# A change to a kernel

A Trainium2 kernel in raw Bass. Each change is traced through the code before it is run; then its result is given, and at the end why.

## The reference

~~~python
import jax, jax.numpy as jnp
from jax import lax
import numpy as np
D_MODEL = 1024
BATCH = 1
SEQ = 256
DEPTH = 2
N_MEM = 256
POOL_WINDOWS = (2, 4, 8, 16)
N_POOL_GROUPS = 4
POOL_WIDTH = D_MODEL // 2
POOL_GROUP = POOL_WIDTH // N_POOL_GROUPS
CONV_WIDTH = D_MODEL // 2
CONV_K = 3
N_XHEADS = 4
XHEAD_DIM = D_MODEL // N_XHEADS
D_FF = 2816
N_EXPERTS = 8
TOP_K = 2
D_FF_EXPERT = 3584
EPS = 1e-6
N_DENSE = (DEPTH + 1) // 2
N_MOE = DEPTH // 2
IN_WIDTH = POOL_WIDTH + 3 * CONV_WIDTH + 2 * D_MODEL
kernel_name = "hybrid_pool_shortconv_xattn_moe"
def rmsnorm(x, g):
    xf = x.astype(jnp.float32)
    y = xf * lax.rsqrt(jnp.mean(xf * xf, axis=-1, keepdims=True) + EPS)
    return (y * g.astype(jnp.float32)).astype(x.dtype)
def pool_mixer(u, w_group, scale):
    s = u.shape[1]
    uf = u.astype(jnp.float32)
    pos1 = jnp.arange(1, s + 1, dtype=jnp.float32)[None, :, None]
    outs = []
    for g, w in enumerate(POOL_WINDOWS):
        ug = uf[..., g * POOL_GROUP:(g + 1) * POOL_GROUP]
        cs = jnp.cumsum(ug, axis=1)
        lag = jnp.pad(cs, ((0, 0), (w, 0), (0, 0)))[:, :s]
        mean = (cs - lag) / jnp.minimum(pos1, float(w))
        outs.append(mean - ug)
    p = jnp.stack(outs, axis=2).astype(u.dtype)
    y = jnp.einsum('bsgc,gcd->bsgd', p, w_group)
    return y.reshape(u.shape) * scale
def short_conv(z, conv_w):
    s = z.shape[1]
    zp = jnp.pad(z, ((0, 0), (CONV_K - 1, 0), (0, 0)))
    y = conv_w[0] * zp[:, 0:s]
    for k in range(1, CONV_K):
        y = y + conv_w[k] * zp[:, k:k + s]
    return y
def cross_attention(h, mem_n, wq, wk, wv, wo):
    b, s, _ = h.shape
    m = mem_n.shape[1]
    q = (h @ wq).reshape(b, s, N_XHEADS, XHEAD_DIM)
    k = (mem_n @ wk).reshape(b, m, N_XHEADS, XHEAD_DIM)
    v = (mem_n @ wv).reshape(b, m, N_XHEADS, XHEAD_DIM)
    sc = jnp.einsum('bshd,bmhd->bhsm', q, k).astype(jnp.float32) * (XHEAD_DIM ** -0.5)
    p = jax.nn.softmax(sc, axis=-1).astype(v.dtype)
    o = jnp.einsum('bhsm,bmhd->bshd', p, v).reshape(b, s, D_MODEL)
    return o @ wo
def swiglu(h, wg, wu, wd):
    return (jax.nn.silu(h @ wg) * (h @ wu)) @ wd
def moe_ffn(h, w_router, wg, wu, wd):
    b, s, d = h.shape
    hf = h.reshape(b * s, d)
    logits = (hf @ w_router).astype(jnp.float32)
    topv, topi = lax.top_k(logits, TOP_K)
    wts = jax.nn.softmax(topv, axis=-1)
    gate = jnp.sum(jax.nn.one_hot(topi, N_EXPERTS, dtype=jnp.float32) * wts[..., None], axis=1)
    out = jnp.zeros_like(hf)
    for e in range(N_EXPERTS):
        out = out + gate[:, e:e + 1].astype(hf.dtype) * swiglu(hf, wg[e], wu[e], wd[e])
    return out.reshape(b, s, d)
def setup_inputs(seed: int = 0) -> dict:
    key = jax.random.key(seed)
    ks = jax.random.split(key, 32)
    f32 = jnp.float32
    def nrm(k, shape, fan_in):
        return jax.random.normal(k, shape, f32) * (fan_in ** -0.5)
    def gain(k, shape):
        return 1.0 + 0.05 * jax.random.normal(k, shape, f32)
    return {
        "x": jax.random.normal(ks[0], (BATCH, SEQ, D_MODEL), f32),
        "mem": jax.random.normal(ks[1], (BATCH, N_MEM, D_MODEL), f32),
        "g_mix": gain(ks[2], (DEPTH, D_MODEL)),
        "w_in": nrm(ks[3], (DEPTH, D_MODEL, IN_WIDTH), D_MODEL),
        "w_pool_group": nrm(ks[4], (DEPTH, N_POOL_GROUPS, POOL_GROUP, POOL_GROUP), POOL_GROUP),
        "pool_scale": gain(ks[5], (DEPTH, POOL_WIDTH)),
        "w_pool_out": nrm(ks[6], (DEPTH, POOL_WIDTH, D_MODEL), POOL_WIDTH),
        "conv_w": nrm(ks[7], (DEPTH, CONV_K, CONV_WIDTH), CONV_K),
        "w_conv_out": nrm(ks[8], (DEPTH, CONV_WIDTH, D_MODEL), CONV_WIDTH),
        "w_mix_out": nrm(ks[9], (DEPTH, D_MODEL, D_MODEL), D_MODEL),
        "g_xattn": gain(ks[10], (DEPTH, D_MODEL)),
        "g_mem": gain(ks[11], (DEPTH, D_MODEL)),
        "w_xq": nrm(ks[12], (DEPTH, D_MODEL, D_MODEL), D_MODEL),
        "w_xk": nrm(ks[13], (DEPTH, D_MODEL, D_MODEL), D_MODEL),
        "w_xv": nrm(ks[14], (DEPTH, D_MODEL, D_MODEL), D_MODEL),
        "w_xo": nrm(ks[15], (DEPTH, D_MODEL, D_MODEL), D_MODEL),
        "g_ffn": gain(ks[16], (DEPTH, D_MODEL)),
        "w_ff_gate": nrm(ks[17], (N_DENSE, D_MODEL, D_FF), D_MODEL),
        "w_ff_up": nrm(ks[18], (N_DENSE, D_MODEL, D_FF), D_MODEL),
        "w_ff_down": nrm(ks[19], (N_DENSE, D_FF, D_MODEL), D_FF),
        "w_router": nrm(ks[20], (N_MOE, D_MODEL, N_EXPERTS), D_MODEL),
        "w_e_gate": nrm(ks[21], (N_MOE, N_EXPERTS, D_MODEL, D_FF_EXPERT), D_MODEL),
        "w_e_up": nrm(ks[22], (N_MOE, N_EXPERTS, D_MODEL, D_FF_EXPERT), D_MODEL),
        "w_e_down": nrm(ks[23], (N_MOE, N_EXPERTS, D_FF_EXPERT, D_MODEL), D_FF_EXPERT),
        "g_final": gain(ks[24], (D_MODEL,)),
    }
def reference(x, mem, g_mix, w_in, w_pool_group, pool_scale, w_pool_out, conv_w, w_conv_out, w_mix_out,
              g_xattn, g_mem, w_xq, w_xk, w_xv, w_xo, g_ffn, w_ff_gate, w_ff_up, w_ff_down,
              w_router, w_e_gate, w_e_up, w_e_down, g_final):
    o_c = POOL_WIDTH
    o_b = o_c + CONV_WIDTH
    o_u = o_b + CONV_WIDTH
    o_g = o_u + CONV_WIDTH
    for l in range(DEPTH):
        h = rmsnorm(x, g_mix[l])
        z = h @ w_in[l]
        u_pool = z[..., :o_c]
        c_gate = z[..., o_c:o_b]
        b_gate = z[..., o_b:o_u]
        u_conv = z[..., o_u:o_g]
        gates = jax.nn.sigmoid(z[..., o_g:].astype(jnp.float32)).astype(x.dtype)
        y_pool = pool_mixer(u_pool, w_pool_group[l], pool_scale[l]) @ w_pool_out[l]
        y_conv = (b_gate * short_conv(c_gate * u_conv, conv_w[l])) @ w_conv_out[l]
        merged = gates[..., :D_MODEL] * y_pool + gates[..., D_MODEL:] * y_conv
        x = x + merged @ w_mix_out[l]
        h = rmsnorm(x, g_xattn[l])
        mem_n = rmsnorm(mem, g_mem[l])
        x = x + cross_attention(h, mem_n, w_xq[l], w_xk[l], w_xv[l], w_xo[l])
        h = rmsnorm(x, g_ffn[l])
        if l % 2 == 0:
            i = l // 2
            x = x + swiglu(h, w_ff_gate[i], w_ff_up[i], w_ff_down[i])
        else:
            i = l // 2
            x = x + moe_ffn(h, w_router[i], w_e_gate[i], w_e_up[i], w_e_down[i])
    return rmsnorm(x, g_final)
_drawn_inputs = setup_inputs
def setup_inputs(seed=0):
    import zlib
    import numpy as np
    out = dict(_drawn_inputs(seed))
    spreads = {}
    factors = {'g_xattn': 3.273, 'g_mem': 2.887}
    for name, (base, spread) in spreads.items():
        noise = np.random.default_rng([zlib.crc32(name.encode()), seed]).standard_normal(out[name].shape)
        drawn = base * np.exp(spread * noise) if base else spread * noise
        out[name] = __import__('jax').numpy.asarray(drawn.astype(out[name].dtype))
    for name, factor in factors.items():
        out[name] = (out[name] * factor).astype(out[name].dtype)
    return out
~~~

## The kernel

This version passes the check below. Parts that the changes do not touch are left out, as marked.

~~~python
import concourse.bass as bass
from concourse import mybir
F32 = mybir.dt.float32
F32R = mybir.dt.float32r
I32 = mybir.dt.int32
ALU = mybir.AluOpType
ACT = mybir.ActivationFunctionType
AX_X = mybir.AxisListType.X
P = 128
EPS = 1e-6
UNIT = 2048
RAW = 6
SPL = 3
SG = 3
CAP = 32 * SG
LOW = 32 * (SG - 1)
BIG = 3.0e38
HP = P // 2
QP = P // 4
FIRST = 7
# ... lines 21 to 24 left out
ROUNDS = 2
def trunk(nc, a, out):
    SEQ, D = a["x"].shape[1:]
    DEPTH = a["w_in"].shape[0]
    NT, KD = SEQ // P, D // P
    HALF = D // 2
    NG = HALF // P
    DFF = a["w_ff_gate"].shape[2]
    NE, DFE = a["w_e_gate"].shape[1], a["w_e_gate"].shape[3]
    NH = 4
    HD = D // NH
    C = 512
    WIDE = (512, 384)
    OVER = ROUNDS * NE
    COLS = NE - 1 + OVER + 1
    WINDOWS = (2, 4, 8, 16)
    PAD = max(WINDOWS)
    CK = a["conv_w"].shape[1]
    FH = DFF // 2
# ... lines 44 to 49 stand in the diff
        for k in range(0, kts, per):
            units.append((w, k, min(per, kts - k), col, cols))
    def add_square(w, chunks=(0, 1)):
# ... lines 53 to 79 left out
    U0 = len(units)
# ... lines 81 to 87 left out
    place_of = {}
    def place(name, shape, dt, where=None):
        size = 4
        for s in shape[1:]:
            size *= s
        if where is None:
            where = at["top"]
            at["top"] += (size + 63) // 64 * 64
        place_of[name] = where
        return nc.alloc_sbuf_tensor_at(name, shape, dt, offset=where)
# ... lines 98 to 102 left out
    kT = place("kT", [P, KD, SEQ], F32)
# ... lines 104 to 118 left out
    ring, ring_end = moe_top + 8192, at["top"]
    ident = place("ident", [P, P], F32)
# ... lines 121 to 127 left out
    rstd = place("rstd", [P, NORMS, NT], F32)
    mhalf = place("minus_half", [P, NT], F32)
    mx = place("max_s", [P, DEPTH, NH, NT], F32)
# ... lines 131 to 137 stand in the diff
    xm = place("mem_norm", [P, NT, D], F32, sc + 24576)
    rows = place("const_rows", [P, P], F32, sc + 8192)
    cg = place("c_gateT", [P, NG, SEQ], F32, sc)
    bg = place("b_gateT", [P, NG, SEQ], F32, sc + 4096)
    up = place("u_pool_pad", [P, NG, PAD + SEQ], F32, sc + 8192)
# ... lines 143 to 152 left out
    hg = place("h_tok", [P, NT, D], F32, place_of["kT"])
    m0 = moe_top
    def moe(name, shape, dt, region):
        t = place(name, shape, dt, region[0])
        n = 4
        for s in shape[1:]:
            n *= s
        region[0] += (n + 63) // 64 * 64
        assert region[0] <= region[1], name
        return t
    work = [m0, m0 + 6144]
    fixed = [m0 + 6144, m0 + 8192]
    small = [place_of["w_group"], place_of["w_group"] + 2048]
# ... lines 166 to 172 stand in the diff
    ones = moe("ones", [P, P], F32, fixed)
    wr2 = moe("w_rout_parts", [P, KD, 2 * NE], F32R, fixed)
    rev = moe("rev_index", [P, NT, NE], F32, small)
    rt = [moe(f"route{i}", [P, NT, NE], F32, small) for i in range(6)]
    rc = [moe(f"route_c{i}", [P, NT], F32, small) for i in range(9)]
    lgt = moe("logits", [P, NT, NE], F32, small)
    pos = moe("rank", [P, NT, NE], F32, small)
    gate = moe("gate", [P, NT, NE], F32, small)
    posv = moe("rank_of_visit", [P, NT, COLS], F32, small)
    gatev = moe("gate_of_visit", [P, NT, COLS], F32, small)
    above, within = [moe(f"rank_{n}", [P, NT, NE], F32, small) for n in ("above", "within")]
# ... lines 184 to 186 left out
    e_iota = moe("expert_iota", [P, NE], F32, tables)
    rank_of = moe("rank_of_visit_no", [P, NE], F32, tables)
    by_load = moe("rank_by_load", [P, NE], F32, tables)
    eid = moe("expert_of_visit", [P, NE], I32, tables)
    nvis = moe("last_visit", [P, 1], I32, tables)
    gc = moe("gate_slot", [P, 1], F32, tables)
    first_silu = moe("first_silu", [P, 1], F32, tables)
# ... lines 194 to 204 stand in the diff
    TURN = len(order)
    order += [("gate", 1, k) for k in range(4, KD)] + [("up", 1, k) for k in range(KD)]
    order += [("down", 0, k) for k in range(2, 8)] + [("down", 1, k) for k in range(4)]
    BODY = len(order)
    def first_of(w, g):
        return order.index((w, g, 0))
# ... lines 211 to 222 left out
    def covered(i):
        other = range(TURN, BODY) if i < TURN else range(TURN)
        return max(n for n in other if span[n][0] < span[i][1])
    names = """const_loaded mem_loaded mem_t1_loaded x_loaded wpg_loaded wrt_loaded gbc_loaded setup_done
        consts_done consts_used hi_ready lo_ready unit_used sumsq_ready rstd_ready xn_ready tp_done hi_evac
# ... lines 228 to 235 stand in the diff
        ctx.enter_context(nc.sbuf_tensor("arena", [P, arena_size // 4], F32))
        ps = ctx.enter_context(nc.psum_tensor("ps", [P, 8, 512], F32))
        s = {n: ctx.enter_context(nc.semaphore(n)) for n in names}
        raw_loaded = [ctx.enter_context(nc.semaphore(f"raw_loaded{i}")) for i in range(RAW)]
        moe_loaded = [ctx.enter_context(nc.semaphore(f"moe_loaded{i}")) for i in range(BODY)]
# ... lines 241 to 247 left out
        def bank(b):
            return ps[:, b, :]
# ... lines 250 to 254 left out
            return t[:, 0:nk * nn].rearrange("p (k n) -> p k n", k=nk)
        def cols(ap, c):
# ... lines 257 to 264 stand in the diff
        def groups_of(v):
            return SG - 1 if isinstance(v, int) and v in LIGHT else SG
        def landed(v):
            return every(v, 16, 16)
# ... lines 269 to 274 left out
        with nc.Block() as block:
            @block.sync
            def _(sp):
                def load_unit(u):
                    w, k, nk, col, nn = units[u]
                    if u >= RAW:
                        sp.wait_ge(s["lo_ready"], u - RAW + 1)
# ... lines 282 to 285 left out
                sp.dma_start(xm[:, 0, :], mem_rows[:, 0, :]).then_inc(s["mem_loaded"], 16)
                sp.dma_start(xm[:, 1:, :], mem_rows[:, 1:, :]).then_inc(s["mem_t1_loaded"], 16)
# ... lines 288 to 296 left out
                sp.dma_start(x[:], a["x"][0].rearrange("(t p) d -> p t d", p=P)).then_inc(s["x_loaded"], 16)
                load_unit(2)
# ... lines 299 to 304 stand in the diff
                        sp.dma_start(xm[:], mem_rows).then_inc(s["mem_loaded"], 16)
                        sp.wait_ge(s["group_done"], 1)
                        sp.dma_start(wpg[:], a["w_pool_group"][1].rearrange("g c d -> c g d")).then_inc(s["wpg_loaded"], 16)
                    load_unit(u)
                sp.wait_ge(s["merged_ready"], 2 * DEPTH)
                sp.dma_start(gbc[:], a["g_ffn"][1:2, :].broadcast_to([P, D])).then_inc(s["gbc_loaded"], 16)
                def load_expert_unit(i, e):
                    w, g, k = order[i]
                    if w == "down":
                        r, n = WIDE[g] // P, words(i) // D
                        q, part = divmod(k, r // n)
                        r0 = 4 * WIDE[0] * g + q * WIDE[g]
                        src = a["w_e_down"][0][bass.ds(e, 1), r0:r0 + WIDE[g], :].rearrange("e (p r) n -> p (e r) n", r=r)
                        src = src[:, part * n:(part + 1) * n, :]
                        dst = unit_t[i][:].rearrange("p (r n) -> p r n", n=D)
                    else:
                        c0 = 4 * WIDE[0] * g
                        src = a["w_e_" + w][0][bass.ds(e, 1), k * P:(k + 1) * P, c0:c0 + 4 * WIDE[g]].rearrange("e p n -> p e n")
                        dst = unit_t[i][:].rearrange("p (r n) -> p r n", r=1)
                    sp.dma_start(dst, src).then_inc(moe_loaded[i], 16)
# ... lines 325 to 333 stand in the diff
                        sp.wait_ge(s["unit_used"], mix_start[-1])
                    elif 3 <= block < 7:
                        sp.wait_ge(s["lo_ready"], U0 - RAW + block - 3 + 1)
                    elif block == 7:
                        sp.wait_ge(s["scores_done"], NH * DEPTH)
                    elif block == 8:
                        sp.wait_ge(s["o_done"], NH * DEPTH)
                    elif 12 <= block < 14:
                        sp.wait_ge(s["lo_ready"], U0 - 2 + block - 12 + 1)
                    elif 14 <= block < 20:
                        sp.wait_ge(s["unit_used"], U0 - SPL + (block - 14) // 2 + 1)
                    elif block == 20:
                        sp.wait_ge(s["unit_used"], U0)
                left = 0
                for i in range(TURN):
# ... lines 349 to 351 left out
                    load_expert_unit(i, FIRST)
                for i in range(TURN, BODY):
                    ring_wait(i, 0)
# ... lines 355 to 368 stand in the diff
            @block.gpsimd
            def _(pool):
                chain = [0]
                def link(ins):
                    chain[0] += 1
                    ins.then_inc(s["pool_chain"], 1)
                    pool.wait_ge(s["pool_chain"], chain[0])
                link(pool.memset(ident[:], 0.0))
                link(pool.affine_select(out=ident[:], in_=ident[:], compare_op=ALU.not_equal, fill=1.0, base=0,
                                        pattern=[[-1, P]], channel_multiplier=1))
                link(pool.memset(mhalf[:], -0.5))
                link(pool.iota(inv[:, :, :], pattern=[[0, NG], [1, PAD]], base=1, channel_multiplier=0,
# ... lines 381 to 386 stand in the diff
                    pool.wait_ge(s["sumsq_ready"], parts)
                    link(pool.tensor_tensor(sst[:, n, 0, :], ss[:, n, 0, :], ss[:, n, 1, :], ALU.add))
                    link(pool.tensor_scalar(sst[:, n, 1, :], sst[:, n, 0, :], 1.0 / D, EPS, ALU.mult, ALU.add))
                    pool.tensor_tensor(rstd[:, n, :], sst[:, n, 1, :], mhalf[:], ALU.pow).then_inc(s["rstd_ready"], 1)
                def pads(u_first):
                    pool.wait_ge(s["unit_used"], u_first + 1)
# ... lines 393 to 404 left out
                link(pool.iota(rev[:, :, :], pattern=[[0, NT], [-1, NE]], base=NE, channel_multiplier=0,
                               allow_small_or_imprecise_dtypes=True))
# ... lines 407 to 412 stand in the diff
                          allow_small_or_imprecise_dtypes=True)
                for v, r in enumerate(RANK_OF_VISIT):
                    link(pool.memset(rank_of[:, v:v + 1], float(r)))
                root(7, 32)
                def over_e(r):
                    return r.unsqueeze(1).to_broadcast([P, NE, NE])
                less, at_visit, prod = table
                count, key, cap, eidf, over, any_over, none_over = row
# ... lines 421 to 429 left out
                def total(dst, m):
                    link(pool.tensor_tensor(m[:, :, 0:4], m[:, :, 0:4], m[:, :, 4:8], ALU.add))
                    link(pool.tensor_tensor(m[:, :, 0:2], m[:, :, 0:2], m[:, :, 2:4], ALU.add))
                    link(pool.tensor_tensor(dst, m[:, :, 0], m[:, :, 1], ALU.add))
# ... lines 434 to 462 left out
                pool.wait_ge(s["s_ready"], 1)
# ... lines 464 to 466 left out
                for t in range(NT):
                    per_visit(posv[:, t, 0:NE], within[:, t, :])
                fill_columns(posv, float(CAP), above[:]).then_inc(s["table_ready"], 1)
                pool.wait_ge(s["gate_ready"], 1)
# ... lines 471 to 476 stand in the diff
                def copy(dst, src, scale=1.0):
                    return act.activation(dst, src, ACT.Copy, scale=scale)
                def split_to(u):
                    while p.u <= min(u, U0 - 1):
                        n = p.u
                        act.wait_ge(raw_loaded[n % RAW], 16 * (n // RAW + 1))
                        if n >= SPL:
                            act.wait_ge(s["unit_used"], n - SPL + 1)
                        size = units[n][2] * units[n][4]
                        copy(whi[n % SPL][:, 0:size], raw[n % RAW][:, 0:size]).then_inc(s["hi_ready"], 1)
# ... lines 487 to 504 left out
                def evac_norm(dst, row, lo=0, hi=KD // 2):
                    for kk in range(lo, hi):
                        act.wait_ge(s["tp_done"], p.q + 1)
                        src = bank(6 + p.q % 2).rearrange("p (k t) -> p k t", k=2)
# ... lines 509 to 548 left out
                for l in range(DEPTH):
# ... lines 550 to 659 left out
                    if l == 0:
# ... lines 661 to 667 left out
                        for f in range(2):
                            for i, (c0, n) in enumerate(FCH):
# ... lines 670 to 678 left out
                                copy(Fh[:, 4 * i:4 * i + nf, :], st2[i % 2][:, 0:nf, :]).then_inc(s["hi_evac"], 1)
# ... lines 680 to 689 left out
                        copy(cols(vv, 0), pair(p.c).rearrange("p (t n) -> p t n", t=NT)).then_inc(pair_free[p.c % 3], 1)
                        p.c += 1
                def gathered(v):
# ... lines 693 to 715 stand in the diff
                def act_t_copy(g, v, n_groups):
                    w = n_groups * WIDE[g]
                    act.wait_ge(s["t_done"], every(v, NG2, g + 1))
# ... lines 719 to 725 stand in the diff
                act.wait_ge(s["sel_ready"], 1)
                act.activation(rc[3][:], rc[2][:], ACT.Exp).then_inc(s["exp2_done"], 1)
                act.activation(first_silu[:], mhalf[:, 0:1], ACT.Silu)
                gathered(0)
                act.wait_ge(s["zero_done"], 1)
# ... lines 731 to 734 left out
                last = act.value_load(nvis[0:1, 0:1], min_val=NE - 1, max_val=NE - 1 + OVER)
# ... lines 736 to 740 left out
            def _(dve):
                p = At()
                chain = [0]
                def link(ins):
                    chain[0] += 1
                    ins.then_inc(s["dve_chain"], 1)
                    dve.wait_ge(s["dve_chain"], chain[0])
# ... lines 748 to 989 left out
                def first_max(src, top, hot, tmp, r):
                    link(dve.tensor_reduce(top[:], src, AX_X, ALU.max))
                    for t in range(NT):
                        last = dve.scalar_tensor_tensor(out=tmp[:, t, :], in0=src[:, t, :], scalar=top[:, t:t + 1],
# ... lines 994 to 996 left out
                    for t in range(NT):
                        last = dve.tensor_scalar(hot[:, t, :], rev[:, t, :], r[:, t:t + 1], None, ALU.is_equal)
                    link(last)
                first_max(lg, rc[0], rt[0], rt[1], rc[4])
                link(dve.scalar_tensor_tensor(out=rt[2][:], in0=rt[0][:], scalar=-BIG, in1=lg, op0=ALU.mult, op1=ALU.add))
                first_max(rt[2][:], rc[1], rt[3], rt[1], rc[5])
                dve.tensor_tensor(rt[4][:], rt[0][:], rt[3][:], ALU.add).then_inc(s["hot_ready"], 1)
# ... lines 1004 to 1036 stand in the diff
                    n = WIDE[g]
                    dve.wait_ge(s["unit_used"], every(v, BODY, U0 + end_of("up", g)))
                    dve.wait_ge(s["silu_ready"], every(v, NG2, g + 1))
# ... lines 1040 to 1068 stand in the diff
                link(dve.reciprocal(rc[5][:], rc[4][:]))
                link(dve.tensor_tensor(rc[6][:], rc[3][:], rc[5][:], ALU.mult))
                for t in range(NT):
                    last = dve.tensor_scalar(rt[5][:, t, :], rt[3][:, t, :], rc[6][:, t:t + 1], None, ALU.mult)
# ... lines 1073 to 1080 left out
                last = dve.value_load(nvis[0:1, 0:1], min_val=NE - 1, max_val=NE - 1 + OVER)
# ... lines 1082 to 1085 left out
            def _(pe):
# ... lines 1087 to 1093 left out
                def chunk_t(n_units, xs, ready, between=None):
                    take_pair()
                    o = tiles_of(p.c)
                    for j in range(n_units):
# ... lines 1098 to 1100 left out
                        for k in range(nk):
                            ready(k0 + k)
                            for d in range(nn // P):
                                for n, (wi, xi) in enumerate(PASSES):
                                    first = j == 0 and k == 0 and n == 0
                                    last = j == n_units - 1 and k == nk - 1 and n == 2
# ... lines 1107 to 1346 left out
                pe.matmul(bank(1)[:, 0:2 * NE], ones[:], both, start=True, stop=True).then_inc(s["count_done"], 1)
                def gather(n):
                    pe.wait_ge(s["s_ready"], n)
                    for k in range(KD):
                        o = bank(3 + k // 4)[:, (k % 4) * P:(k % 4 + 1) * P]
                        for t in range(NT):
                            ins = pe.matmul(o, hg[:, t, k * P:(k + 1) * P], S[:, t, :], start=t == 0, stop=t == NT - 1)
                        if k % 4 == 3:
                            ins.then_inc(s["g_done"], 1)
                def unit_landed(i, v):
                    pe.wait_ge(moe_loaded[i], landed(v))
                def gate_up(i, v, n_groups):
                    w_name, g, k = order[i]
                    n = WIDE[g]
                    b0 = 3 if w_name == "up" else 0
# ... lines 1362 to 1369 stand in the diff
                    if w_name == "gate" and g == 0 and k % 4 == 0:
                        pe.wait_ge(s[f"he{k // 4}_ready"], every(v, 1, 1))
# ... lines 1372 to 1376 left out
                    ins.then_inc(s["unit_used"], 1)
                def act_t_(g, v, n_groups):
                    pe.wait_ge(s["act_ready"], every(v, NG2, g + 1))
# ... lines 1380 to 1382 left out
                    ins.then_inc(s["t_done"], 1)
                def down(i, v, n_groups):
                    _, g, part = order[i]
# ... lines 1386 to 1391 stand in the diff
                    for k in range(n):
                        for h in range(n_groups):
                            lhs = aT[g][:, h * r + b0 + k, q0 * QP:(q0 + 1) * QP]
                            for q in range(4):
                                ins = pe.matmul(o[q * QP:(q + 1) * QP, h * 256:(h + 1) * 256], lhs,
                                                w[:, k, q * 256:(q + 1) * 256],
# ... lines 1398 to 1439 stand in the diff
                    visit(v)
                visit(last, groups_of(NE - 1), more=False)
        PIECES = [(c, t) for t in range(NT) for c in range(2)]
        with nc.Block() as block:
            @block.scalar
            def _(act):
                used = groups_of(NE - 1) * QP
# ... lines 1447 to 1449 left out
                ins.then_inc(s["tail_y32"], 1)
                for c, done in enumerate(("tail_y32", "tail_y32d")):
                    act.wait_ge(s[done], 1)
                    act.activation(yh[0:used, c * C:(c + 1) * C], y32[0:used, c * C:(c + 1) * C], ACT.Copy, scale=gc[0:used, 0:1]
                                   ).then_inc(s["tail_y"], 1)
                for n, (c, t) in enumerate(PIECES):
                    act.wait_ge(s["tail_x"], n + 1)
                    act.activation(xn[:, t, c * C:(c + 1) * C], x[:, t, c * C:(c + 1) * C], ACT.Square,
                                   accum_out=ss[:, 8, c, t:t + 1]).then_inc(s["tail_ss"], 1)
# ... lines 1459 to 1462 left out
            def _(dve):
                used = groups_of(NE - 1) * QP
# ... lines 1465 to 1473 left out
                for n, (c, t) in enumerate(PIECES):
                    dve.wait_ge(s["tail_sc"], n + 1)
                    xs = x[:, t, c * C:(c + 1) * C]
                    dve.tensor_tensor(xs, xs, bank(n), ALU.add).then_inc(s["tail_x"], 1)
# ... lines 1478 to 1526 left out
~~~

## The check

Each version is built for the chip and then run in the instruction-level simulator with its race detector on. The run must end, and the outputs must be finite and agree with the reference within bounds. A version can fail by a data race, a semaphore race, a deadlock, NaN or inf, wrong values, a read of memory that it has not written, or a refusal by the build. The simulator fills memory that was never written with NaN and refuses most reads of bytes that still belong to an earlier tile.

## Change 1, to the kernel above

~~~diff
--- before.py
+++ after.py
@@ -44,6 +44,10 @@
     FT = FH // P
     FCH = [(c, min(C, FH - c)) for c in range(0, FH, C)]
     assert NT == 2 and KD == 8 and NG == 4 and DEPTH == 2 and FH % P == 0 and DFE == 4 * sum(WIDE)
+    h_rows_dram = nc.dram_tensor("h_by_visit", [COLS * CAP, D], F32, kind="Internal").ap()
+    y_rows_dram = nc.dram_tensor("y_by_visit", [COLS * CAP, D], F32, kind="Internal").ap()
+    h_visit = h_rows_dram.rearrange("(v r) d -> v r d", r=CAP)
+    y_visit = y_rows_dram.rearrange("(v r) d -> v r d", r=CAP)
     units = []
     def add_units(w, kts, col, cols):
         per = UNIT // cols if cols == C else 4
@@ -131,7 +135,7 @@
     nmx = place("neg_max", [P, DEPTH, NH, NT], F32)
     sm = place("sum_s", [P, DEPTH, NH, NT], F32)
     rs = place("rsum_s", [P, DEPTH, NH, NT], F32)
-    place("act_tok1", [P, C], F32)
+    zeros = place("act_tok1", [P, C], F32)
     assert at["top"] <= nc.sbuf_usable_end, (at["top"], nc.sbuf_usable_end)
     arena_size = at["top"] - nc.sbuf_base
     xn = place("x_norm", [P, NT, D], F32, sc)
@@ -166,7 +170,8 @@
     tables = [place_of["act_tok1"], place_of["act_tok1"] + 2048]
     late = [place_of["a_hi"], place_of["a_hi"] + 8192]
     act_t = moe("act_tok", [P, SG * WIDE[0]], F32, work)
-    y32 = place("y_slots", [P, D], F32, m0)
+    hrow = place("h_slot_rows", [P, D], F32, place_of["kT"])
+    y32 = place("y_slots", [P, D], F32, place_of["kT"] + 4096)
     gbc = place("g_rows", [P, D], F32, m0)
     iota = moe("iota_slots", [P, P], F32, fixed)
     tri = moe("strict_upper", [P, P], F32, fixed)
@@ -194,11 +199,20 @@
     he = moe("h_slots", [P, KD, CAP], F32, late)
     S = moe("sel_tok", [P, NT, P], F32, late)
     ST = moe("sel_slot", [P, SEQ], F32R, late)
+    visit_no, visit_of, own_row, over_row = [moe(f"row_part{i}", [P, NE], F32, late) for i in range(4)]
+    row_in, row_over = [moe(f"row_of_pick{i}", [P, NT, NE], F32, late) for i in range(2)]
+    row_of = moe("row_of", [P, 2, NT], F32, late)
+    before_last = moe("before_last", [P, 2, NT], F32, late)
+    pick_gate = moe("gate_of_pick", [P, 2, NT], F32, late)
+    h_row = moe("h_row_index", [P, 2, NT], I32, late)
+    y_row = moe("y_row_index", [P, 2, NT], I32, late)
     yh = place("y_hi", [P, D], F32R, place_of["mem_hi"])
     yl = place("y_lo", [P, D], F32R, place_of["mem_hi"] + 4096)
     aT = [place("actT", [P, SG * WIDE[0] // P, P], F32, place_of["mem_lo"]),
           place("actT_end", [P, SG * WIDE[1] // P, P], F32, m0)]
     gfin = place("g_final_rows", [P, D], F32, ring)
+    picked = place("y_of_pick", [P, 2, NT, D], F32, ring + 6144)
+    PICKED_UNIT = 25
     order = []
     order += [("gate", 0, k) for k in range(KD)] + [("up", 0, k) for k in range(KD)]
     order += [("gate", 1, k) for k in range(4)] + [("down", 0, k) for k in range(2)]
@@ -228,8 +242,8 @@
         pads_ready pooled_ready group_done conv_ready yc_ready merged_f merged_ready scores_done max_ready
         exp_done probs_ready o_done o_ready ff_ready dve_chain pool_chain wrh_ready wrl_ready
         x_half count_done hg_ready logits_done hot_ready gatev_ready sel_ready rank_done exp2_done visits_ready count_ready eid_ready table_ready gate_ready
-        zero_done t_done g_done sc_done ts_done silu_ready he0_ready he1_ready yact_done ydve_done yhi_ready act_ready
-        actT_ready y_ready xadd_done st_ready s_ready tail_y32 tail_y32d tail_y tail_yl tail_sc tail_x tail_ss tail_r
+        zero_done h_zeroed h_stored h_loaded y_stored row_done picked_loaded pick_ready t_done g_done ts_done silu_ready he0_ready he1_ready yact_done ydve_done act_ready
+        actT_ready st_ready s_ready last_s_ready tail_y32 tail_y32d tail_y tail_yl tail_sc tail_x tail_ss tail_r
         tail_xg tail_o tail_o1 gfin_loaded stored""".split()
     import contextlib
     with contextlib.ExitStack() as ctx:
@@ -257,8 +271,8 @@
             return ap[:, :, c * C:(c + 1) * C]
         NG2 = len(WIDE)
         T_AFTER = (end_of("up", 0) + 1, end_of("up", 1) + 1)
-        SCATTER_AFTER, SCATTER_BANKS = 2, (3, 4, 6, 7)
-        ST_AFTER = first_of("up", 0) - 1
+        ST_AFTER = first_of("up", 1) - 1
+        Y_AFTER = TURN + 3
         GATHER_AFTER = BODY - 2
         def every(v, per, n):
             return v * per + n
@@ -299,6 +313,10 @@
                 load_unit(3)
                 sp.dma_start(wpg[:], a["w_pool_group"][0].rearrange("g c d -> c g d")).then_inc(s["wpg_loaded"], 16)
                 sp.dma_start(wrt[:], a["w_router"][0].rearrange("(k p) e -> p k e", p=P)).then_inc(s["wrt_loaded"], 16)
+                sp.wait_ge(s["setup_done"], 1)
+                for v in (NE - 1, COLS - 1):
+                    sp.dma_start(h_visit[v, 0:LOW, :].rearrange("r (c n) -> (r c) n", n=C), zeros[:]).then_inc(s["h_zeroed"], 16)
+                sp.dma_start(y_visit[COLS - 1, 0:LOW, :].rearrange("r (c n) -> (r c) n", n=C), zeros[:]).then_inc(s["y_stored"], 16)
                 for u in range(4, U0):
                     if u == q_start[0] + 4:
                         sp.wait_ge(s["merged_ready"], 2)
@@ -325,9 +343,24 @@
                 def ring_wait(i, v):
                     n = covered(i) - (BODY if i < TURN else 0)
                     sp.wait_ge(s["unit_used"], every(v, BODY, U0 + n + 1))
-                def load(e, v):
+                def load_rows(v, n_groups):
+                    sp.wait_ge(s["h_stored"], 16 * 2 * NT)
+                    n = n_groups * QP
+                    src = h_visit[bass.ds(v, 1), 0:n, :].rearrange("v r d -> r (v d)")
+                    sp.dma_start(hrow[0:n, :], src).then_inc(s["h_loaded"], 16)
+                def store_rows(v, n_groups):
+                    for done in ("yact_done", "ydve_done"):
+                        sp.wait_ge(s[done], every(v, 1, 0))
+                    n = n_groups * QP
+                    dst = y_visit[bass.ds(v - 1, 1), 0:n, :].rearrange("v r d -> r (v d)")
+                    sp.dma_start(dst, y32[0:n, :]).then_inc(s["y_stored"], 16)
+                def load(e, v, n_groups=SG, after_groups=SG):
                     for i in range(BODY):
                         ring_wait(i, v)
+                        if i == 0:
+                            load_rows(v, n_groups)
+                        elif i == Y_AFTER:
+                            store_rows(v, after_groups)
                         load_expert_unit(i, e)
                 def trunk_left(block):
                     if block == 1:
@@ -355,14 +388,15 @@
                     load_expert_unit(i, FIRST)
                 sp.wait_ge(s["eid_ready"], 1)
                 for v in range(1, NE - 1):
-                    load(sp.value_load(eid[0:1, v:v + 1], min_val=0, max_val=NE - 1), v)
+                    load(sp.value_load(eid[0:1, v:v + 1], min_val=0, max_val=NE - 1), v,
+                         groups_of(v), groups_of(v - 1))
                 sp.wait_ge(s["visits_ready"], 1)
                 last = sp.value_load(nvis[0:1, 0:1], min_val=NE - 1, max_val=NE - 1 + OVER)
                 with sp.If(last > NE - 1):
                     for r in range(ROUNDS):
                         with sp.Fori(0, NE) as e:
                             load(e, e + (NE - 1 + r * NE))
-                load(sp.value_load(eid[0:1, NE - 1:NE], min_val=0, max_val=NE - 1), last)
+                load(sp.value_load(eid[0:1, NE - 1:NE], min_val=0, max_val=NE - 1), last, groups_of(NE - 1))
                 sp.wait_ge(s["unit_used"], every(last, BODY, U0 + TURN + 1))
                 sp.dma_start(gfin[:], a["g_final"].rearrange("(a d) -> a d", a=1).broadcast_to([P, D])
                              ).then_inc(s["gfin_loaded"], 16)
@@ -381,6 +415,7 @@
                                allow_small_or_imprecise_dtypes=True))
                 for g, w in enumerate(WINDOWS):
                     link(pool.tensor_scalar(inv[:, g, :], inv[:, g, :], float(w), None, ALU.min))
+                link(pool.memset(zeros[:], 0.0))
                 pool.memset(rows[ROWS:, :], 0.0).then_inc(s["setup_done"], 1)
                 pool.wait_ge(s["setup_done"], 1)
                 def root(n, parts):
@@ -407,6 +442,8 @@
                 link(pool.memset(ones[:], 1.0))
                 link(pool.affine_select(out=tri[:], in_=ones[:], compare_op=ALU.is_gt, fill=0.0, base=0,
                                         pattern=[[1, P]], channel_multiplier=-1))
+                pool.wait_ge(s["h_zeroed"], 16 * 2)
+                pool.wait_ge(s["y_stored"], 16)
                 pool.memset(iota[:, CAP:], -float(NE * SEQ))
                 pool.memset(gc[:], 0.0).then_inc(s["setup_done"], 1)
                 pool.iota(e_iota[:, :], pattern=[[1, NE]], base=0, channel_multiplier=0,
@@ -471,6 +508,55 @@
                 for t in range(NT):
                     per_visit(gatev[:, t, 0:NE], gate[:, t, :])
                 fill_columns(gatev, 0.0, gate[:]).then_inc(s["gatev_ready"], 1)
+                pool.wait_ge(s["gatev_ready"], 1)
+                def over_t(r):
+                    return r[:].unsqueeze(1).to_broadcast([P, NT, NE])
+                link(pool.tensor_copy(visit_no[:], e_iota[:]))
+                link(pool.tensor_scalar(visit_no[:, NE - 1:NE], any_over[:, 0:1], float(OVER), float(NE - 1), ALU.mult, ALU.add))
+                link(pool.tensor_tensor(prod[:], at_visit[:].rearrange("p v e -> p e v"), over_e(visit_no[:]), ALU.mult))
+                total(visit_of[:], prod)
+                link(pool.tensor_scalar(own_row[:], visit_of[:], float(CAP), -1.0, ALU.mult, ALU.add))
+                link(pool.tensor_scalar(over_row[:], e_iota[:], float(CAP), float((NE - 1) * CAP - 1), ALU.mult, ALU.add))
+                link(pool.tensor_scalar(row_over[:], above[:], float(CAP), float((NE - 1) * CAP), ALU.is_gt, ALU.mult))
+                link(pool.tensor_tensor(row_over[:], row_over[:], above[:], ALU.add))
+                link(pool.tensor_tensor(row_over[:], row_over[:], over_t(over_row), ALU.add))
+                link(pool.tensor_tensor(row_in[:], pos[:], over_t(own_row), ALU.add))
+                link(pool.tensor_tensor(row_over[:], row_over[:], row_in[:], ALU.subtract))
+                link(pool.tensor_scalar(within[:], above[:], 0.0, None, ALU.is_gt))
+                link(pool.tensor_tensor(row_over[:], row_over[:], within[:], ALU.mult))
+                link(pool.tensor_tensor(row_in[:], row_in[:], row_over[:], ALU.add))
+                for c, hot in enumerate((rt[0], rt[3])):
+                    link(pool.tensor_tensor(row_over[:], row_in[:], hot[:], ALU.mult))
+                    for n in (4, 2):
+                        link(pool.tensor_tensor(row_over[:, :, 0:n], row_over[:, :, 0:n], row_over[:, :, n:2 * n], ALU.add))
+                    link(pool.tensor_tensor(row_of[:, c, :], row_over[:, :, 0], row_over[:, :, 1], ALU.add))
+                pool.tensor_copy(h_row[:], row_of[:]).then_inc(s["row_done"], 1)
+                pool.wait_ge(s["row_done"], 1)
+                for c in range(2):
+                    for t in range(NT):
+                        pool.indirect_dma_start(h_rows_dram[:, :], bass.IndirectOffsetOnAxis(ap=h_row[:, c, t:t + 1], axis=0),
+                                                hg[:, t, :], None).then_inc(s["h_stored"], 16)
+                link(pool.tensor_scalar(key[:, 0:1], visit_no[:, NE - 1:NE], float(CAP), None, ALU.mult))
+                flat_row = row_of[:].rearrange("p c t -> p (c t)")
+                link(pool.tensor_tensor(before_last[:].rearrange("p c t -> p (c t)"), flat_row,
+                                        key[:, 0:1].to_broadcast([P, 2 * NT]), ALU.subtract))
+                link(pool.tensor_scalar(before_last[:], before_last[:], 0.0, None, ALU.is_lt))
+                for c, g in enumerate((rc[5], rc[6])):
+                    link(pool.tensor_tensor(pick_gate[:, c, :], g[:], before_last[:, c, :], ALU.mult))
+                no_row = float((COLS - 1) * CAP)
+                link(pool.tensor_scalar(row_of[:], row_of[:], no_row, None, ALU.subtract))
+                link(pool.tensor_tensor(row_of[:], row_of[:], before_last[:], ALU.mult))
+                link(pool.tensor_scalar(row_of[:], row_of[:], no_row, None, ALU.add))
+                pool.tensor_copy(y_row[:], row_of[:]).then_inc(s["row_done"], 1)
+                pool.wait_ge(s["row_done"], 2)
+                last = pool.value_load(nvis[0:1, 0:1], min_val=NE - 1, max_val=NE - 1 + OVER)
+                pool.wait_ge(s["unit_used"], every(last, BODY, U0 + PICKED_UNIT + 1))
+                pool.wait_ge(s["y_stored"], every(last, 16, 16))
+                for c in range(2):
+                    for t in range(NT):
+                        pool.indirect_dma_start(picked[:, c, t, :], None, y_rows_dram[:, :],
+                                                bass.IndirectOffsetOnAxis(ap=y_row[:, c, t:t + 1], axis=0)
+                                                ).then_inc(s["picked_loaded"], 16)
             @block.scalar
             def _(act):
                 p = At()
@@ -693,23 +779,19 @@
                     act.wait_ge(s["g_done"], every(v, 2, 1))
                     copy(he[:, 0:4, :], bank(3).rearrange("p (k c) -> p k c", c=P)[:, :, 0:CAP]
                          ).then_inc(s["he0_ready"], 1)
-                def y_hi(v, n_groups):
-                    used = n_groups * QP
+                def y_out(v, n_groups):
                     act.wait_ge(s["unit_used"], every(v, BODY, U0))
+                    if not isinstance(v, int) or v > 1:
+                        act.wait_ge(s["y_stored"], every(v, 16, 0))
                     for q in range(2):
                         for g in range(n_groups):
                             ins = copy(y_rows(g, q), y_piece(g, q))
                     ins.then_inc(s["yact_done"], 1)
-                    for c, done in enumerate(("yact_done", "ydve_done")):
-                        act.wait_ge(s[done], every(v, 1, 1))
-                        copy(yh[0:used, c * C:(c + 1) * C], y32[0:used, c * C:(c + 1) * C], gc[0:used, 0:1]).then_inc(s["yhi_ready"], 1)
                 def silu(g, v, n_groups):
                     n = WIDE[g]
                     act.wait_ge(s["unit_used"], every(v, BODY, U0 + end_of("gate", g)))
                     if g:
                         act.wait_ge(s["t_done"], every(v, NG2, g))
-                    else:
-                        act.wait_ge(s["y_ready"], every(v, 2, 2))
                     act.activation(act_t[:, 0:n_groups * n].rearrange("p (h b c) -> p h b c", h=n_groups, c=P),
                                    ps[:, 0:n_groups, 0:n].rearrange("p h (c b) -> p h b c", c=P), ACT.Silu
                                    ).then_inc(s["silu_ready"], 1)
@@ -719,7 +801,8 @@
                     copy(aT[g][:].rearrange("p f c -> p (f c)")[:, 0:w],
                          ps[:, 3:6, :].rearrange("p a b -> p (a b)")[:, 0:w]).then_inc(s["actT_ready"], 1)
                 def visit(v, n_groups=SG, after_groups=SG):
-                    y_hi(v, after_groups)
+                    if not isinstance(v, int) or v:
+                        y_out(v, after_groups)
                     for g in range(NG2):
                         silu(g, v, n_groups)
                         act_t_copy(g, v, n_groups)
@@ -1004,33 +1087,24 @@
                 h_rows(1)
                 link(dve.tensor_tensor(rc[8][:], rc[1][:], rc[0][:], ALU.subtract))
                 dve.tensor_tensor(rc[2][:], rc[8][:], rstd[:, NORMS - 2, :], ALU.mult).then_inc(s["sel_ready"], 1)
-                def select(n, ranks):
+                def select(n, ranks, ready):
                     for t in range(NT):
                         ins = dve.tensor_scalar(S[:, t, :], iota[:], ranks[:, t, n], None, ALU.is_equal)
-                    ins.then_inc(s["s_ready"], 1)
+                    ins.then_inc(s[ready], 1)
                 def gathered(v):
                     dve.wait_ge(s["g_done"], every(v, 2, 2))
                     dve.tensor_copy(he[:, 4:, :], bank(4).rearrange("p (k c) -> p k c", c=P)[:, :, 0:CAP]
                                     ).then_inc(s["he1_ready"], 1)
-                def y_lo(v, n_groups):
-                    used = n_groups * QP
+                def y_out(v, n_groups):
                     dve.wait_ge(s["unit_used"], every(v, BODY, U0))
+                    if not isinstance(v, int) or v > 1:
+                        dve.wait_ge(s["y_stored"], every(v, 16, 0))
                     for q in range(2, 4):
                         for g in range(n_groups):
                             ins = dve.tensor_copy(y_rows(g, q), y_piece(g, q))
                     ins.then_inc(s["ydve_done"], 1)
-                    for c in range(2):
-                        cc = slice(c * C, (c + 1) * C)
-                        dve.wait_ge(s["yhi_ready"], every(v, 2, c + 1))
-                        dve.scalar_tensor_tensor(out=yl[0:used, cc], in0=y32[0:used, cc], scalar=gc[0:used, 0:1],
-                                                 in1=yh[0:used, cc].bitcast(F32), op0=ALU.mult, op1=ALU.subtract).then_inc(s["y_ready"], 1)
-                def add_piece(n, v):
-                    dve.wait_ge(s["sc_done"], every(v, 4, n + 1))
-                    t, c = n // 2, n % 2
-                    xs = x[:, t, c * C:(c + 1) * C]
-                    dve.tensor_tensor(xs, xs, bank(SCATTER_BANKS[n]), ALU.add).then_inc(s["xadd_done"], 1)
-                def slot_rows(v):
-                    dve.wait_ge(s["ts_done"], every(v, 1, 1))
+                def slot_rows():
+                    dve.wait_ge(s["ts_done"], 1)
                     dve.tensor_copy(ST[:], bank(5)[:, 0:SEQ])
                     dve.tensor_copy(gc[:], bank(5)[:, SEQ:SEQ + 1]).then_inc(s["st_ready"], 1)
                 def act_rows(g, v, n_groups):
@@ -1040,29 +1114,39 @@
                     rows_ = act_t[:, 0:n_groups * n].rearrange("p (h b c) -> p h b c", h=n_groups, c=P)
                     dve.tensor_tensor(rows_, rows_, ps[:, 3:3 + n_groups, 0:n].rearrange("p h (c b) -> p h b c", c=P),
                                       ALU.mult).then_inc(s["act_ready"], 1)
+                def add_picked():
+                    dve.wait_ge(s["row_done"], 2)
+                    dve.wait_ge(s["picked_loaded"], 16 * 2 * NT)
+                    for c in range(2):
+                        for t in range(NT):
+                            last_add = dve.scalar_tensor_tensor(out=x[:, t, :], in0=picked[:, c, t, :], scalar=pick_gate[:, c, t:t + 1],
+                                                                in1=x[:, t, :], op0=ALU.mult, op1=ALU.add)
+                        link(last_add)
                 def visit(v, n_groups=SG, after_groups=SG, more=True):
-                    y_lo(v, after_groups)
-                    for n in range(4):
-                        add_piece(n, v)
-                    slot_rows(v)
+                    if not isinstance(v, int) or v:
+                        y_out(v, after_groups)
+                    if not more:
+                        dve.wait_ge(s["table_ready"], 1)
+                        select(bass.ds(v, 1), posv, "last_s_ready")
                     act_rows(0, v, n_groups)
-                    if more:
-                        dve.wait_ge(s["table_ready"], 1)
-                        select(bass.ds(every(v, 1, 1), 1), posv)
+                    if not more:
+                        slot_rows()
                     act_rows(1, v, n_groups)
                     if more:
                         gathered(every(v, 1, 1))
+                    else:
+                        add_picked()
                 dve.wait_ge(s["rank_done"], 1)
                 rk = bank(0)[:, 0:NT * NE].rearrange("p (t e) -> p t e", t=NT)
                 link(dve.scalar_tensor_tensor(out=pos[:], in0=rk, scalar=1.0, in1=rt[4][:], op0=ALU.add,
                                               op1=ALU.mult))
-                select(slice(FIRST, FIRST + 1), pos)
+                select(slice(FIRST, FIRST + 1), pos, "s_ready")
                 dve.wait_ge(s["count_done"], 1)
                 dve.tensor_copy(rt[1][:], bank(1)[:, 0:NT * NE].rearrange("p (t e) -> p t e", t=NT)
                                 ).then_inc(s["count_ready"], 1)
                 for y in (yh, yl):
-                    dve.memset(y[CAP:, :].bitcast(F32), 0.0)
-                dve.memset(ps[:, 6:8, :], 0.0).then_inc(s["zero_done"], 1)
+                    ins = dve.memset(y[LOW:, :].bitcast(F32), 0.0)
+                ins.then_inc(s["zero_done"], 1)
                 gathered(0)
                 dve.wait_ge(s["exp2_done"], 1)
                 link(dve.tensor_scalar(rc[4][:], rc[3][:], 1.0, None, ALU.add))
@@ -1362,8 +1446,7 @@
                     if k == 0 and w_name == "gate" and g:
                         pe.wait_ge(s["silu_ready"], every(v, NG2, g))
                     elif k == 0 and w_name == "up" and g == 0:
-                        pe.wait_ge(s["xadd_done"], every(v, 4, 4))
-                        pe.wait_ge(s["st_ready"], every(v, 1, 1))
+                        pe.wait_ge(s["he1_ready"], every(v, 1, 1))
                     elif k == 0 and w_name == "up":
                         pe.wait_ge(s["actT_ready"], every(v, NG2, g))
                     unit_landed(i, v)
@@ -1386,6 +1469,9 @@
                     r, n = WIDE[g] // P, words(i) // D
                     q0, b0 = divmod(part * n, r)
                     pe.wait_ge(s["actT_ready"], every(v, NG2, g + 1))
+                    if g == 0 and part == 0:
+                        for done in ("yact_done", "ydve_done"):
+                            pe.wait_ge(s[done], every(v, 1, 0))
                     unit_landed(i, v)
                     w = unit_t[i][:].rearrange("p (r n) -> p r n", n=D)
                     o = ps[:, 6:8, :].rearrange("p a b -> p (a b)")
@@ -1398,42 +1484,42 @@
                                                 start=g == 0 and part == 0 and k == 0 and h % 2 == 0,
                                                 stop=i == BODY - 1 and k == n - 1, skip_group_check=True)
                     ins.then_inc(s["unit_used"], 1)
-                def scatter(v):
-                    pe.wait_ge(s["he1_ready"], every(v, 1, 1))
-                    pe.wait_ge(s["y_ready"], every(v, 2, 2))
-                    for n, b in enumerate(SCATTER_BANKS):
-                        t, c = n // 2, n % 2
-                        for m, y in enumerate((yh, yl)):
-                            ins = pe.matmul(bank(b), ST[:, t * P:(t + 1) * P], y[:, c * C:(c + 1) * C],
-                                            start=m == 0, stop=m == 1)
-                        ins.then_inc(s["sc_done"], 1)
                 def slot_t(v):
                     pe.wait_ge(s["gatev_ready"], 1)
+                    pe.wait_ge(s["last_s_ready"], 1)
                     for t in range(NT):
                         pe.transpose(bank(5)[:, t * P:(t + 1) * P], S[:, t, :], ident[:])
                     for t in range(NT):
                         ins = pe.matmul(bank(5)[:, SEQ:SEQ + 1], S[:, t, :],
-                                        gatev[:, t, bass.ds(every(v, 1, 0), 1)], start=t == 0, stop=t == NT - 1)
+                                        gatev[:, t, bass.ds(v, 1)], start=t == 0, stop=t == NT - 1)
                     ins.then_inc(s["ts_done"], 1)
+                def rows_t(v, n_groups):
+                    pe.wait_ge(s["h_loaded"], every(v, 16, 0))
+                    n = n_groups * QP
+                    for k in range(KD):
+                        o = bank(3 + k // 4)[:, (k % 4) * P:(k % 4) * P + n]
+                        ins = pe.transpose(o, hrow[0:n, k * P:(k + 1) * P], ident[0:n, 0:n])
+                        if k % 4 == 3:
+                            ins.then_inc(s["g_done"], 1)
                 keep_clock(4)
                 pe.wait_ge(s["hg_ready"], NT)
                 gather(1)
                 pe.wait_ge(s["zero_done"], 1)
                 pe.wait_ge(s["count_ready"], 1)
-                def visit(v, n_groups=SG, more=True):
+                def visit(v, n_groups=SG, next_groups=SG, more=True):
                     for i in range(BODY):
+                        if i == ST_AFTER + 1 and not more:
+                            pe.wait_ge(s["st_ready"], 1)
                         (down if order[i][0] == "down" else gate_up)(i, v, n_groups)
-                        if i == SCATTER_AFTER:
-                            scatter(v)
-                        if i == ST_AFTER:
+                        if i == ST_AFTER and not more:
                             slot_t(v)
                         for g in range(NG2):
                             if i == T_AFTER[g]:
                                 act_t_(g, v, n_groups)
                         if more and i == GATHER_AFTER:
-                            gather(every(v, 1, 2))
+                            rows_t(every(v, 1, 1), next_groups)
                 for v in range(STEADY):
-                    visit(v, groups_of(v))
+                    visit(v, groups_of(v), groups_of(v + 1))
                 pe.wait_ge(s["visits_ready"], 1)
                 last = pe.value_load(nvis[0:1, 0:1], min_val=NE - 1, max_val=NE - 1 + OVER)
                 with pe.Fori(STEADY, last) as v:
~~~

### Trace

1. The hunks in order.
   - New Internal DRAM `h_rows_dram` and `y_rows_dram`, `[COLS*CAP, D]`, with COLS = 8-1+16+1 = 24 and CAP = 96.
   - `act_tok1` gets the name `zeros`. `hrow` and `y32` go to kT and kT+4096.
   - Small tiles are added in `late`, and `picked` goes at ring+6144.
   - The semaphore list changes, and ST_AFTER, Y_AFTER and the scatter constants change.
   - SP stores zeros, loads `hrow` and stores `y32` per visit. `load` takes group counts.
   - Pool fills zeros, waits for `h_zeroed`, computes row indices, scatters `hg` and gathers `picked`.
   - ACT and DVE replace the y_hi/y_lo splitting with `y_out`. DVE adds the picks once. The select and slot rows move to the last visit.
   - PE replaces the per-visit scatter and gather with `rows_t`.

2. Layout. `order` has 8+8+4+2 = 22 entries (TURN), then 4+8+6+4 = 22 more, so BODY = 44. `late` holds he 3072, S 1024, ST 1024, row parts 4*64, row_of_pick 2*64 and five 64-byte tiles: 5824 of 8192 B. It fits.

3. Do the zero stores race with reuse of the `tables` bytes? `link(pool.memset(zeros[:], 0.0))` precedes the first `setup_done`, on which SP waits. Each store maps 64 rows to 128 rows of 512, matching `[P, C]`. Pool waits `h_zeroed` 32 and `y_stored` 16 before `iota(e_iota)`. Both full counts are awaited, so reuse is ordered.

4. `hg`, `hrow` and `y32` share the 8192 bytes of kT. Can `hrow` arrive while `hg` is read? `load_rows` waits `h_stored` 64, the full count of four scatters. The preceding ring wait names a visit-0 unit, which PE issues after `gather(1)`. `y_out(1)` waits `unit_used` U0+44. PE ran `rows_t(1)` at i = 42 after `h_loaded` 16, itself behind `h_stored`. Both overwrites are ordered.

5. Count `y_stored`. The initial store gives 16. `store_rows(v)` writes visit v-1 and brings it to 16v+16. `y_out(2)` waits 32: initial plus store 1. `y_out(7)` waits 112: initial plus stores 1 to 6. The final gather waits `every(last, 16, 16)` = 128 for last = 7, so the store of visit 6 is included. Each store follows `yact_done` and `ydve_done` at v, so two stores are never in flight together. No partial sum can satisfy a wait.

6. Is there a wait cycle? SP's store is at Y_AFTER = 25. PE's first down unit of the visit is at 20 and waits `yact_done` v, which depends on the previous visit's units and the previous store. PE's `rows_t(v+1)` at 42 needs the load at i = 0 of SP's next visit, whose ring wait concerns an early second-half unit, before 42. For visit 1 the load also needs the pool index work, which follows router results rather than PE's later units. No cycle appears.

7. PSUM. `rows_t` writes banks 3 and 4 at i = 42, after the second-group `down` waited `actT_ready`; the copies out of banks 3:6 have finished. In the last visit `slot_t` writes bank 5 after i = 25, beyond the first `actT_ready` wait at i = 20. `st_ready` holds up unit 26 until DVE has read bank 5. The banks close.

8. Row numbers. An ordinary pick gets 96*visit + pos - 1. An overflow pick gets (7+e)*96 + above - 1; above 96, the extra 7*96 replaces the e-block by the second-round block with rank above-96. With last = 7, rows at or past 672 are masked and redirected to 23*96, whose y row is zeroed. Indices and gates agree.

9. `picked` is 2*2*1024*4 = 16384 B at ring+6144. `gfin` waits for unit TURN at the ring's start. If the second-half 6144-byte gate units follow contiguously, units 23 to 25 cover 6144 to 24576 and PICKED_UNIT = 25 closes the reuse. The span table is left out; nothing printed contradicts it.

10. Who writes every byte of `h_visit[v]` before `load_rows`? Zeros go to `for v in (NE - 1, COLS - 1)`, rows 0:64 only. The other writers are four scatters, one row per token pick: 2*256 = 512 rows altogether. `load_rows(v, n_groups)` reads 96 rows, or 64 for a light visit.

11. Run visit 1 with an expert of, for illustration, 70 tokens: rows 96 to 165 are written, while the load reads 96 to 191. Rows 166 to 191 have no writer under any name. The experts average 64 picks, so steady visits of 96 or 64 rows have unfilled slots unless each count exactly fills its reserved size. Visits 1 to 6 are outside the zeroed set. Ordering by `h_stored` does not supply those rows.

12. Are the stray slots harmless? In the old `gather`, an empty column of S gave zero. Now `pe.transpose(o, hrow[0:n, ...], ident[0:n, 0:n])` reads unwritten rows. They pass through he, gate/up, Silu and down in their slots, then into `y_visit`. The picks name only occupied rows, so ideal transposes keep outputs finite. Still, the check treats an unwritten read or NaN along the way as failure, so unused outputs do not remove the suspicion.

13. Last visit: its 64 zeroed h rows suit a light group count, and `y[LOW:]` is cleared for yh and yl. That protects the remaining one-hot scatter but says nothing about visits 1 to 6. The four scatters name distinct pick rows; how the detector judges their whole-table operand is unknown.

14. Weighing: semaphore totals, placement and bank reuse close. The first `load_rows` already includes slots never stored, essentially on every schedule. The expected failure is an unwritten DRAM read, seen as NaN at or just after that load. The doubt is whether the simulator tolerates NaN in discarded slots.

Verdict before the run: it reads memory that it has not written, or goes out of bounds (chance of passing: 35 in 100).

### Result

The version produced NaN or inf.

~~~text
NonfiniteError: h_by_visit has 12288 nan elements, 18.75%
~~~

## Trying a fix

Step 10 found it. The 12288 NaN elements in `h_by_visit` are 12 rows of 1024, and 18.75% makes the view read 64 rows, a light visit with 52 stored. Every row `load_rows` may read, overflow visits included, needs a zero before the scatters.

~~~diff
--- before.py
+++ after.py
@@ -315,6 +315,7 @@
                 sp.dma_start(wrt[:], a["w_router"][0].rearrange("(k p) e -> p k e", p=P)).then_inc(s["wrt_loaded"], 16)
                 sp.wait_ge(s["setup_done"], 1)
-                for v in (NE - 1, COLS - 1):
+                for v in range(1, COLS):
                     sp.dma_start(h_visit[v, 0:LOW, :].rearrange("r (c n) -> (r c) n", n=C), zeros[:]).then_inc(s["h_zeroed"], 16)
+                    sp.dma_start(h_visit[v, LOW:CAP, :].rearrange("r (c n) -> (r c) n", n=C // 2), zeros[:, 0:C // 2]).then_inc(s["h_zeroed"], 16)
                 sp.dma_start(y_visit[COLS - 1, 0:LOW, :].rearrange("r (c n) -> (r c) n", n=C), zeros[:]).then_inc(s["y_stored"], 16)
                 for u in range(4, U0):
@@ -443,5 +444,5 @@
                 link(pool.affine_select(out=tri[:], in_=ones[:], compare_op=ALU.is_gt, fill=0.0, base=0,
                                         pattern=[[1, P]], channel_multiplier=-1))
-                pool.wait_ge(s["h_zeroed"], 16 * 2)
+                pool.wait_ge(s["h_zeroed"], 16 * 2 * (COLS - 1))
                 pool.wait_ge(s["y_stored"], 16)
                 pool.memset(iota[:, CAP:], -float(NE * SEQ))
~~~

Two disjoint stores now fill 64 and 32 rows of each of visits 1 to 23, in shapes of 128 by 512 and 128 by 256. Pool waits for all 46 stores, 736 counts, before it reuses `zeros` or scatters, so neither overwrite races. No SBUF is added. The remaining risk is the gather from `y_by_visit`, whose whole table is its operand and is only partly written; a check of the picked rows alone would pass. Chance of passing: 72 in 100.

The patched version passed the check.

The run confirms the cure: `load_rows` now meets written rows, and the change's scatter and load stay. Nothing was run on a chip. The forecast's remaining risk did not show: the final gather passed although `y_by_visit` is only partly written. Whether overflow visits ran is not shown, so their zeroed rows are not proven by this run. In the SP queue `load_unit(4)` now follows 47 zero stores, 46 to `h_by_visit` and one to `y_by_visit`, where the change had three.

## Why change 1 failed

The check fills unwritten memory with NaN and tests what a DMA reads, so every row of a loaded block needs a writer. A wait on `h_stored` orders writes but adds no rows. Before the change, `gather` multiplied by `S`, and an empty slot's column came out zero.

Chip harm is unclear. Stray slots are never picked, so finite stale bytes would be discarded. Stale NaN bits could matter if the fp32 transpose multiplies by the identity (not run).

The trace in hindsight. The verdict before the run was right. Steps 10 and 11 decided it. The illustration in step 11 used a 96-row load with 26 empty rows; the message fits a 64-row load. Step 9 rested on the left-out `span` table. Step 6's "early second-half unit" rested on it too, and step 13's "light group count" on the left-out `LIGHT`. The result settles the doubt in step 14: the check does not tolerate NaN in slots that are later discarded. The doubt in step 13 about the scatters' whole-table operand is settled too: the load waits for `h_stored`, so the four scatters had run without a complaint. The same question for the final gather from `y_by_visit` was settled by the patched version, which left that table's zeroing as it was and passed.

To carry over. When a one-hot matmul gather is replaced by a scatter to DRAM and a fixed-size block load, count the rows written against the rows loaded. The matmul gave zeros for empty slots; the DRAM table needs its own writer for them.
